# Two-layer transformer trunk with windowed pooling, differential attention and squared-ReLU MLPs

A Trainium2 kernel in raw Bass, and a series of changes to it. Each change is traced through the code, then its result is given.

The kernel runs five engine programs side by side, ordered by explicit semaphores. Weights arrive in strips of eight halves through four `raw` slots on the sync queue; the scalar engine writes a rounded copy to `w_hi`, the vector engine writes the remainder to `w_lo`, and the tensor engine forms each product from three matmuls (hi by hi, hi by lo, lo by hi). In the first layer, `bands` turns the normalised `x_norm` into windowed sums in the PSUM banks `T`, the vector engine scales them into `pooled`, and they are split into `b_hi` and `b_lo` as operands for the pooling weights. Products land in the `PAIR` or `X` banks, and those of the pooling, attention-output and MLP-output weights are added to the residual `h`. Attention, whose constants (identity, mask, rotary tables) lie in `keep`, and two MLPs looping with `Fori` over strips follow.

## The inputs

The reference program's inputs, by name, type and shape:

~~~text
x: float32 [1, 256, 2048]
mix_norm: float32 [2, 2048]
mlp_norm: float32 [2, 2048]
pool_w: float32 [1, 4, 512, 512]
pool_scale: float32 [1, 2048]
kv_norm: float32 [2048]
w_kv: float32 [2048, 4096]
w_q: float32 [1, 2048, 2048]
lam: float32 [1, 4, 128]
subln: float32 [1, 256]
w_o: float32 [1, 2048, 2048]
w_mlp_in: float32 [2, 2048, 8192]
w_mlp_out: float32 [2, 8192, 2048]
final_norm: float32 [2048]
~~~

## The kernel

This version passes the check below. Parts that the changes do not touch are left out, as marked.

~~~python
import math
from contextlib import ExitStack
import numpy as np
import concourse.bass as bass
from concourse import mybir
F32 = mybir.dt.float32
F32R = mybir.dt.float32r
ACT = mybir.ActivationFunctionType
ALU = mybir.AluOpType
AX = mybir.AxisListType
P = 128
D = 2048
SEQ = 256
TB = SEQ // P
FF = 4 * D
SW = 512
NG = D // SW
HALVES = 2 * NG
RAW = 4
HEADS = 8
HD = 128
VD = 256
PAIRS = HEADS // 2
ROT = HD // 4
CHUNK = 64
WINDOWS = (2, 4, 8, 16)
EPS = 1e-6
SM_SCALE = HD ** -0.5
LAM_INIT = 0.8 - 0.6 * math.exp(-0.3 * 1)
MASKED = -3.0e38
NJ = FF // SW
S_POOL = 0
S_MLP = (1, 1 + 2 * NJ + 3 * PAIRS + PAIRS)
S_KV = 1 + 2 * NJ
S_Q = S_KV + 2 * PAIRS
S_O = S_Q + PAIRS
STRIPS = S_MLP[1] + 2 * NJ
H_POOL = 0
H_MLP = (NG, NG + NG * NJ + NG * PAIRS)
H_O = NG + NG * NJ
R_H = {0: 0, 1: NG + NJ}
R_U = {0: NG}
R_K = R_H[1] + NG
ATT = []
for _t in range(1, PAIRS + 3):
    if _t - 1 < PAIRS:
        ATT.append(("q", _t - 1))
    if _t - 3 >= 0:
        ATT.append(("o", _t - 3))
R_ATT = {what: R_K + PAIRS + n for n, what in enumerate(ATT)}
R_H[2] = R_K + PAIRS + len(ATT)
R_U[1] = R_H[2] + NG
X_H = {0: 0, 1: NG + NJ}
X_U = {0: NG}
X_O = X_H[1] + NG
X_H[2] = X_O + PAIRS
X_U[1] = X_H[2] + NG
C_IDENT, C_MASK, C_COS, C_SIN = 0, P, P + 384, P + 384 + TB * 4 * ROT
C_END = C_SIN + TB * 4 * ROT
C_BAND, C_COUNT = 0, 4 * 384
C_POOL_END = C_COUNT + 4 * SEQ
DVE_PIECES = [(0, slice(0, D // 2)), (0, slice(D // 2, D)), (1, slice(D // 2, D))]
ACT_PIECES = [(1, slice(0, D // 2))]
G_MIX, G_MLP, G_KV, G_SUB, G_ROWS = 0, 32, 64, 80, 82
def shape_constants():
    keep = np.zeros((P, C_END), np.float32)
    keep[:, C_IDENT:C_IDENT + P] = np.eye(P, dtype=np.float32)
    mask = np.zeros((P, 384), np.float32)
    mask[:CHUNK, CHUNK:P] = MASKED
    mask[:CHUNK, P + 192:P + 256] = MASKED
    keep[:, C_MASK:C_MASK + 384] = mask
    pos = np.arange(SEQ, dtype=np.float32)
    freq = np.float32(500000.0) ** (-np.arange(0, ROT, 2, dtype=np.float32) / np.float32(ROT))
    ang = (pos[:, None] * freq[None, :]).astype(np.float32)
    cos, sin = np.cos(ang.astype(np.float64)), np.sin(ang.astype(np.float64))
    cc = np.concatenate([cos, cos], 1).reshape(TB, P, 1, ROT)
    ss = np.concatenate([-sin, sin], 1).reshape(TB, P, 1, ROT)
    for at, tab in ((C_COS, cc), (C_SIN, ss)):
        full = np.broadcast_to(tab, (TB, P, 4, ROT)).transpose(1, 0, 2, 3)
        keep[:, at:at + TB * 4 * ROT] = full.reshape(P, -1).astype(np.float32)
    pool = np.zeros((P, C_POOL_END), np.float32)
    t = np.arange(SEQ)[:, None]
    s = np.arange(SEQ)[None, :]
    for g, w in enumerate(WINDOWS):
        count = np.minimum(np.arange(SEQ) + 1, w)
        band = ((t <= s) & (t > s - w)).astype(np.float32) - np.diag(count).astype(np.float32)
        pool[:, C_BAND + g * 384:C_BAND + g * 384 + 256] = band[:P]
        pool[:, C_BAND + g * 384 + 256:C_BAND + (g + 1) * 384] = band[P:, P:]
        pool[:, C_COUNT + g * SEQ:C_COUNT + (g + 1) * SEQ] = (np.float32(1) / count.astype(np.float32))[None]
    return keep, pool
def trunk(nc, x, mix_norm, mlp_norm, pool_w, pool_scale, kv_norm, w_kv, w_q, lam, subln, w_o,
          w_mlp_in, w_mlp_out, final_norm, keep_consts, pool_consts, out):
    with ExitStack() as ctx:
        def sb(name, shape, dt=F32, scope=ctx):
            return scope.enter_context(nc.sbuf_tensor(name, shape, dt))
        def sem(name):
            return ctx.enter_context(nc.semaphore(name))
# ... lines 98 to 132 left out
        scratch = sb("scratch", [P, 10752])
        def place(at, *shape):
            n = int(np.prod(shape))
            ap = scratch[:, at:at + n]
            if len(shape) == 2:
                ap = ap.rearrange("p (a b) -> p a b", b=shape[1])
            if len(shape) == 3:
                ap = ap.rearrange("p (a b c) -> p a b c", b=shape[1], c=shape[2])
            return ap
# ... lines 142 to 158 left out
        psum = [ctx.enter_context(nc.psum_tensor(f"bank{i}", [P, 512], F32)) for i in range(8)]
        X = psum[0:2]
        PAIR = (psum[2:4], psum[4:6])
        T = psum[6:8]
# ... lines 163 to 188 left out
        pooled_hi = sem("pooled_hi")
        pooled_lo = sem("pooled_lo")
        scaled_done = sem("scaled_done")
        relu_done = sem("relu_done")
# ... lines 193 to 218 left out
        stored = sem("stored")
        def a_tile(kt):
            return (a_hi0[:, kt, :], a_lo0[:, kt, :]) if kt < 8 else (a_hi1[:, kt - 8, :], a_lo1[:, kt - 8, :])
        def b_tile(kt):
            return b_hi[:, kt, :], b_lo[:, kt, :]
        def o_tile(t, c):
            return a_tile(4 * t + c) if t < 2 else b_tile(4 * (t - 2) + c)
        U_FIRST, U_LAST = 8, 12
        block = ctx.enter_context(nc.Block())
        @block.sync
        def _(sp):
            def load_strip(s, source, first=False):
                for n in range(HALVES):
                    if not (first and n < RAW):
                        sp.wait_ge(lo_ready, s * HALVES + n - RAW + 1)
                    sp.dma_start(raw[:, n % RAW], source(n // 2, n % 2)).then_inc(raw_landed[n % RAW], 16)
            in_view = w_mlp_in.rearrange("l (c p) n -> l p c n", p=P)
            out_view = w_mlp_out.rearrange("l (c p) n -> l p c n", p=P)
            kv_view = w_kv.rearrange("(c p) n -> p c n", p=P)
            q_view = w_q.rearrange("l (c p) n -> l p c n", p=P)
            o_view = w_o.rearrange("l (c p) n -> l p c n", p=P)
            pool_view = pool_w.rearrange("l g (c p) n -> l g p c n", p=P)
            def in_rows(view, col):
                return lambda g, hf: view[:, 4 * g + 2 * hf:4 * g + 2 * hf + 2, bass.ds(col, SW)]
            def out_rows(view, j):
                return lambda g, hf: view[:, bass.ds(4 * j + 2 * hf, 2), SW * g:SW * (g + 1)]
            def load_mlp(layer):
                s0 = S_MLP[layer]
                load_strip(s0, in_rows(in_view[layer], 0))
                load_strip(s0 + 1, in_rows(in_view[layer], SW))
                with nc.sync.Fori(1, NJ - 1) as j:
                    load_strip(s0 + 2 * j, out_rows(out_view[layer], j - 1))
                    load_strip(s0 + 2 * j + 1, in_rows(in_view[layer], (j + 1) * SW))
                load_strip(s0 + 2 * NJ - 2, out_rows(out_view[layer], NJ - 2))
                load_strip(s0 + 2 * NJ - 1, out_rows(out_view[layer], NJ - 1))
            for tb in range(TB):
                sp.dma_start(h[:, tb, :], x[0, tb * P:(tb + 1) * P, :]).then_inc(x_landed[tb], 16)
            sp.dma_start(pool_keep, pool_consts).then_inc(pool_landed, 16)
            load_strip(S_POOL, lambda g, hf: pool_view[0, g][:, 2 * hf:2 * hf + 2, :], first=True)
            load_mlp(0)
            with nc.sync.Fori(0, PAIRS) as j:
                load_strip(S_KV + 2 * j, in_rows(kv_view, j * SW))
                load_strip(S_KV + 2 * j + 1, in_rows(kv_view, j * SW + D))
            with nc.sync.Fori(0, PAIRS) as t:
                load_strip(S_Q + t, in_rows(q_view[0], t * SW))
            with nc.sync.Fori(0, PAIRS) as t:
                load_strip(S_O + t, out_rows(o_view[0], t))
            sp.wait_ge(o_done, 2 * PAIRS)
            sp.dma_start(final_row, final_norm.partition_broadcast(P)).then_inc(final_landed, 16)
            load_mlp(1)
            for i, (tb, cols) in enumerate(DVE_PIECES):
                sp.wait_ge(result_dve, i + 1)
                sp.dma_start(out[0, tb * P:(tb + 1) * P, cols], result[:, tb, cols]).then_inc(stored, 16)
            sp.wait_ge(stored, 16 * (len(DVE_PIECES) + len(ACT_PIECES)))
        @block.gpsimd
        def _(pool):
            nc.gpsimd.memset(neg_half[:], -0.5).then_inc(half_set, 1)
            pool.wait_ge(half_set, 1)
            def inv_rms(k):
                pool.wait_ge(mean_done, k + 1)
                nc.gpsimd.tensor_tensor(rms[:, k, :], mean[:, k, :], neg_half[:, 0:TB], ALU.pow).then_inc(rms_done, 1)
            for k in range(3):
# ... lines 281 to 287 left out
        def _(act):
            def split(s, g, first=False):
                for n in (2 * g, 2 * g + 1):
                    act.wait_ge(raw_landed[n % RAW], 16 * (2 * s + n // RAW + 1))
                    if not first:
                        act.wait_ge(pe_done, (s - 1) * HALVES + n + 1)
                    nc.scalar.activation(w_hi[:, n], raw[:, n % RAW], ACT.Copy).then_inc(hi_ready, 1)
            def h_squares(k, n, count):
                act.wait_ge(h_added, count)
                for tb in range(TB):
                    done = 1 + (k - 1) * TB * NG + n * TB + tb
                    if n > 0:
                        act.wait_ge(ssq_done, done - 1)
                    nc.scalar.activation(junk[:, tb] if k > 1 else x_norm[:, tb, n * SW:(n + 1) * SW],
                                         h[:, tb, n * SW:(n + 1) * SW], ACT.Square,
                                         accum_out=ssq[:, k, tb, n:n + 1]).then_inc(ssq_done, 1)
            def h_hi(k, n):
                if k == 0 and n == 0:
                    act.wait_ge(gains_ready, 1)
                for b in range(2):
                    act.wait_ge(t_ready, 2 * (R_H[k] + n) + b + 1)
                    for c in (2 * b, 2 * b + 1):
                        src = T[b][:, (c % 2) * SEQ:(c % 2 + 1) * SEQ]
                        kt = 4 * n + c
                        if k == 1:
                            nc.scalar.activation(b_tile(kt)[0], src, ACT.Copy, scale=gain[:, G_MIX + 16 + kt:G_MIX + 17 + kt])
                            col = G_KV + kt
                        else:
                            col = G_MLP + (16 if k == 2 else 0) + kt
                        last = nc.scalar.activation(a_tile(kt)[0], src, ACT.Copy, scale=gain[:, col:col + 1])
                    last.then_inc(t_hi, 1)
            def u_hi(j, layer, at):
                for b in range(2):
                    act.wait_ge(t_ready, 2 * (j + R_U[layer]) + b + 1)
                    nc.scalar.activation(b_hi[:, at + 2 * b:at + 2 * b + 2, :], T[b][:].rearrange("p (c t) -> p c t", c=2),
                                         ACT.Copy).then_inc(t_hi, 1)
            def u_relu(j, layer, s, banks):
                act.wait_ge(pe_done, s * HALVES + HALVES)
                for tb in range(TB):
                    nc.scalar.activation(relu[:, tb], banks[tb][:], ACT.Relu,
                                         scale=rms[:, 2 * layer + 1, tb:tb + 1]).then_inc(relu_done, 1)
# ... lines 329 to 340 left out
                        u_relu(1, layer, s0 + 1, X)
                    split(s0 + 2, g)
                    if g == 1:
                        u_hi(0, layer, U_FIRST)
                with nc.scalar.Fori(1, NJ - 1) as j:
                    for g in range(NG):
                        split(s0 + 2 * j + 1, g)
                    for g in range(NG):
                        if g == 3:
                            act.wait_ge(hidden_done, (j + NJ * layer + 1) * TB)
                            u_relu(j + 1, layer, s0 + 2 * j + 1, X)
                        split(s0 + 2 * j + 2, g)
                        if g == 1:
                            u_hi(j, layer, U_FIRST)
                for g in range(NG):
                    split(s0 + 2 * NJ - 1, g)
                    if g == 1:
                        u_hi(NJ - 1, layer, U_LAST)
                for g in range(NG):
                    if layer == 0:
                        split(s0 + 2 * NJ, g)
                    h_squares(k + 2, g, H_MLP[layer] + NG * (NJ - 1) + g + 1)
                    if layer == 0 and g >= 2:
                        h_hi(1, g - 2)
            act.dma_start(keep[:], keep_consts).then_inc(keep_landed, 16)
            act.dma_start(gain_rows[G_MIX:G_MIX + 32, :], mix_norm.rearrange("l (k p) -> (l k) p", p=P)).then_inc(gains_landed, 16)
            act.dma_start(gain_rows[G_MLP:G_MLP + 32, :], mlp_norm.rearrange("l (k p) -> (l k) p", p=P)).then_inc(gains_landed, 16)
            act.dma_start(gain_rows[G_KV:G_KV + 16, :], kv_norm.rearrange("(k p) -> k p", p=P)).then_inc(gains_landed, 16)
            act.dma_start(gain_rows[G_SUB:G_SUB + 2, :], subln.rearrange("l (k p) -> (l k) p", p=P)).then_inc(gains_landed, 16)
            act.wait_ge(x_landed[0], 16)
            nc.scalar.activation(x_norm[:, 0, :], h[:, 0, :], ACT.Square, accum_out=ssq[:, 0, 0, 0:1]).then_inc(ssq_done, 1)
            act.dma_start(scale_row, pool_scale.rearrange("l d -> (l d)").partition_broadcast(P)).then_inc(scale_landed, 16)
            act.wait_ge(rms_done, 1)
            for n in range(NG):
                for tb in range(TB):
                    cols = slice(n * SW, (n + 1) * SW)
                    nc.scalar.activation(x_norm[:, tb, cols], h[:, tb, cols], ACT.Copy,
                                         scale=rms[:, 0, tb:tb + 1]).then_inc(x_normed, 1)
            split(0, 0, first=True)
            def pooled_to_hi(n):
                for c in range(4):
                    act.wait_ge(pooled_done, 4 * n + c + 1)
                    nc.scalar.activation(b_tile(4 * n + c)[0], pooled[:, c % 2], ACT.Copy).then_inc(pooled_hi, 1)
            pooled_to_hi(0)
            split(0, 1, first=True)
            pooled_to_hi(1)
            split(0, 2, first=True)
            split(0, 3, first=True)
            for g in range(NG):
                if g + 2 < NG:
                    pooled_to_hi(g + 2)
                split(1, g)
                h_squares(1, g, H_POOL + g + 1)
                if g >= 2:
                    h_hi(0, g - 2)
            mlp(0)
            def kq_copy(i, s, r):
                act.wait_ge(pe_done, s * HALVES + HALVES)
                act.wait_ge(t_ready, r)
                for tb in range(TB):
                    nc.scalar.activation(kq[:, tb], PAIR[i][tb][:], ACT.Copy, scale=rms[:, 2, tb:tb + 1]).then_inc(kq_out, 1)
            for g in range(NG):
                if g == 3:
                    act.wait_ge(rms_done, 3)
                    kq_copy(0, S_KV, 2 * R_K)
                split(S_KV + 1, g)
                if g < 2:
# ... lines 408 to 417 left out
            def exps(t, hcs):
                for hc in hcs:
                    act.wait_ge(bias_done, 2 * t + hc // 2 + 1)
                    for qb in range(2):
                        cols = slice(0, 128) if qb == 0 else slice(128, 384)
                        nc.scalar.activation(probs[:, hc, cols], probs[:, hc, cols], ACT.Exp,
                                             bias=row_bias[:, t, 2 * hc + qb:2 * hc + qb + 1], scale=SM_SCALE,
                                             accum_out=row_sum[:, t, 2 * hc + qb:2 * hc + qb + 1]).then_inc(exp_done, 1)
# ... lines 426 to 462 left out
            for i, (tb, cols) in enumerate(ACT_PIECES):
                nc.scalar.activation(result[:, tb, cols], result[:, tb, cols], ACT.Copy, scale=rms[:, 4, tb:tb + 1]).then_inc(result_act, 1)
                act.wait_ge(result_act, i + 1)
                act.dma_start(out[0, tb * P:(tb + 1) * P, cols], result[:, tb, cols]).then_inc(stored, 16)
        @block.vector
        def _(dve):
            def split(s, g):
                for n in (2 * g, 2 * g + 1):
                    dve.wait_ge(hi_ready, s * HALVES + n + 1)
                    nc.vector.tensor_tensor(w_lo[:, n], raw[:, n % RAW], w_hi[:, n].bitcast(F32), ALU.subtract).then_inc(lo_ready, 1)
            def norm_mean(k):
                dve.wait_ge(ssq_done, 1 + k * TB * NG)
                if k:
                    nc.vector.tensor_reduce(ssum[:, k, :], ssq[:, k], AX.X, ALU.add).then_inc(sum_done, 1)
                    dve.wait_ge(sum_done, k)
                src = ssum[:, k, :] if k else ssq[:, 0, :, 0]
                nc.vector.tensor_scalar(mean[:, k, :], src, 1.0 / D, EPS, ALU.mult, ALU.add).then_inc(mean_done, 1)
            def h_lo(k, n):
                for b in range(2):
# ... lines 482 to 494 left out
                    last.then_inc(t_taken, 1)
            def u_lo(j, layer, at):
                for b in range(2):
                    dve.wait_ge(t_hi, 2 * (j + X_U[layer]) + b + 1)
                    tiles = slice(at + 2 * b, at + 2 * b + 2)
                    nc.vector.tensor_tensor(b_lo[:, tiles, :], T[b][:].rearrange("p (c t) -> p c t", c=2),
                                            b_hi[:, tiles, :].bitcast(F32), ALU.subtract).then_inc(t_taken, 1)
            def u_square(j, layer, banks):
                for tb in range(TB):
                    dve.wait_ge(relu_done, (j + NJ * layer) * TB + tb + 1)
                    nc.vector.scalar_tensor_tensor(hidden[:, tb], banks[tb][:], rms[:, 2 * layer + 1, tb:tb + 1], relu[:, tb],
                                                   ALU.mult, ALU.mult).then_inc(hidden_done, 1)
            def h_add(s, g):
                dve.wait_ge(pe_done, s * HALVES + 2 * g + 2)
                cols = slice(g * SW, (g + 1) * SW)
                for tb in range(TB):
                    last = nc.vector.tensor_tensor(h[:, tb, cols], PAIR[g % 2][tb][:], h[:, tb, cols], ALU.add)
                last.then_inc(h_added, 1)
            def mlp(layer):
# ... lines 514 to 542 left out
                for g in range(NG):
                    h_add(s0 + 2 * NJ - 1, g)
                    if layer == 1:
                        cols = slice(g * SW, (g + 1) * SW)
                        dve.wait_ge(final_landed, 16)
                        dve.wait_ge(h_added, H_MLP[1] + NG * (NJ - 1) + g + 1)
                        for tb in range(TB):
                            last = nc.vector.tensor_tensor(result[:, tb, cols], h[:, tb, cols], final_row[:, cols], ALU.mult)
                        last.then_inc(gained, 1)
                    if s0 + 2 * NJ < STRIPS:
                        split(s0 + 2 * NJ, g)
                        if g >= 2:
                            h_lo(1, g - 2)
            dve.wait_ge(x_landed[1], 16)
            nc.vector.tensor_tensor_reduce(x_norm[:, 1, :], h[:, 1, :], h[:, 1, :], 1.0, 0.0, ALU.mult, ALU.add,
                                           ssq[:, 0, 1, 0:1]).then_inc(x_squared, 1)
            dve.wait_ge(x_squared, 1)
            norm_mean(0)
            dve.wait_ge(gains_turned, 1)
            nc.vector.tensor_copy(gain[:], X[0][:, 0:G_ROWS]).then_inc(gains_ready, 1)
            dve.wait_ge(gains_ready, 1)
            nc.vector.tensor_scalar(sub_gain[:], gain[:, G_SUB:G_SUB + 2], 1.0 - LAM_INIT, None, ALU.mult).then_inc(gains_ready, 1)
            dve.wait_ge(pool_landed, 16)
            def pooled_parts(n):
                for b in range(2):
                    dve.wait_ge(band_done, 2 * n + b + 1)
                    for c in (2 * b, 2 * b + 1):
                        kt = 4 * n + c
                        if kt >= 2:
                            dve.wait_ge(pooled_lo, kt - 1)
                        nc.vector.scalar_tensor_tensor(pooled[:, c % 2], T[b][:, (c % 2) * SEQ:(c % 2 + 1) * SEQ],
                                                       gain[:, G_MIX + kt:G_MIX + kt + 1],
                                                       pool_keep[:, C_COUNT + n * SEQ:C_COUNT + (n + 1) * SEQ],
                                                       ALU.mult, ALU.mult).then_inc(pooled_done, 1)
                    for c in (2 * b, 2 * b + 1):
                        kt = 4 * n + c
                        dve.wait_ge(pooled_hi, kt + 1)
                        nc.vector.tensor_tensor(b_tile(kt)[1], pooled[:, c % 2], b_tile(kt)[0].bitcast(F32), ALU.subtract).then_inc(pooled_lo, 1)
            split(0, 0)
            pooled_parts(0)
            split(0, 1)
            pooled_parts(1)
            split(0, 2)
            split(0, 3)
            dve.wait_ge(scale_landed, 16)
            for g in range(NG):
                if g + 2 < NG:
                    pooled_parts(g + 2)
                dve.wait_ge(pe_done, 2 * g + 2)
                if g:
                    dve.wait_ge(h_added, g)
                cols = slice(g * SW, (g + 1) * SW)
                for tb in range(TB):
                    nc.vector.tensor_tensor(scaled[:, tb], PAIR[g % 2][tb][:], scale_row[:, cols], ALU.mult).then_inc(scaled_done, 1)
                for tb in range(TB):
                    dve.wait_ge(scaled_done, TB * g + tb + 1)
                    last = nc.vector.tensor_tensor(h[:, tb, cols], scaled[:, tb], h[:, tb, cols], ALU.add)
                last.then_inc(h_added, 1)
                split(1, g)
                if g >= 2:
                    h_lo(0, g - 2)
            norm_mean(1)
            mlp(0)
            norm_mean(2)
            def rope(i):
                dve.wait_ge(kq_out, (i + 1) * TB)
                heads = kq.rearrange("p b (c d) -> p b c d", d=HD)
                cos = keep[:, C_COS:C_COS + TB * 4 * ROT].rearrange("p (b c d) -> p b c d", b=TB, d=ROT)
                sin = keep[:, C_SIN:C_SIN + TB * 4 * ROT].rearrange("p (b c d) -> p b c d", b=TB, d=ROT)
                hr = ROT // 2
                nc.vector.tensor_tensor(rope_a, heads[:, :, :, 0:ROT], cos, ALU.mult).then_inc(rope_parts, 1)
                nc.vector.tensor_tensor(rope_b[:, :, :, 0:hr], heads[:, :, :, hr:ROT], sin[:, :, :, 0:hr], ALU.mult).then_inc(rope_parts, 1)
                nc.vector.tensor_tensor(rope_b[:, :, :, hr:ROT], heads[:, :, :, 0:hr], sin[:, :, :, hr:ROT], ALU.mult).then_inc(rope_parts, 1)
                dve.wait_ge(rope_parts, (i + 1) * 3)
                nc.vector.tensor_tensor(heads[:, :, :, 0:ROT], rope_a, rope_b, ALU.add).then_inc(rope_done, 1)
            def v_out(j):
                dve.wait_ge(pe_done, (j * 2 + S_KV + 2) * HALVES)
                for tb in range(TB):
                    last = nc.vector.tensor_scalar(v[:, tb, bass.ds(j * SW, SW)], PAIR[1][tb][:], rms[:, 2, tb:tb + 1], None, ALU.mult)
                last.then_inc(v_done, 1)
            def k_turned(j):
                for b in range(2):
                    dve.wait_ge(t_ready, 2 * (j + R_K) + b + 1)
                    nc.vector.tensor_copy(k_t[:, bass.ds(j * 4 + 2 * b, 2), :], T[b][:].rearrange("p (c t) -> p c t", c=2)).then_inc(t_taken, 1)
# ... lines 627 to 650 left out
            QB = (slice(0, 128), slice(128, 384))
            def negative_lambda():
                dve.wait_ge(lam_landed, 16)
                for i in range(2):
                    nc.vector.tensor_tensor_reduce(lam_rows[:, i, :], lam_in[:, 2 * i, :], lam_in[:, 2 * i + 1, :], 1.0, 0.0,
                                                   ALU.mult, ALU.add, lam_dots[:, i:i + 1]).then_inc(lam_dot, 1)
                dve.wait_ge(lam_exped, 1)
                nc.vector.scalar_tensor_tensor(lam_neg[:], lam_exp[:, 1:2], -LAM_INIT, lam_exp[:, 0:1], ALU.add, ALU.subtract).then_inc(lam_ready, 1)
            def maxima(t, half):
                for hc in (2 * half, 2 * half + 1):
                    dve.wait_ge(scores_done, 4 * t + hc + 1)
                    for qb in range(2):
                        nc.vector.tensor_tensor_reduce(probs[:, hc, QB[qb]], X[hc % 2][:, QB[qb]],
                                                       keep[:, C_MASK + QB[qb].start:C_MASK + QB[qb].stop], 1.0, -3.4e38,
                                                       ALU.add, ALU.max, row_max[:, t, 2 * hc + qb:2 * hc + qb + 1]).then_inc(max_done, 1)
                dve.wait_ge(max_done, 8 * t + 4 * half + 4)
                nc.vector.tensor_scalar(row_bias[:, t, 4 * half:4 * half + 4], row_max[:, t, 4 * half:4 * half + 4],
                                        -SM_SCALE, None, ALU.mult).then_inc(bias_done, 1)
            def differences(t):
# ... lines 670 to 676 left out
                for hh in range(2):
                    for qb in range(2):
                        at = 4 * hh + 2 + qb
                        nc.vector.tensor_scalar(probs[:, 2 * hh + 1, QB[qb]], probs[:, 2 * hh + 1, QB[qb]],
                                                row_lam[:, t, at:at + 1], None, ALU.mult).then_inc(second_scaled, 1)
                for hh in range(2):
                    for qb in range(2):
# ... lines 684 to 733 left out
            for tb, cols in DVE_PIECES:
                nc.vector.tensor_scalar(result[:, tb, cols], result[:, tb, cols], rms[:, 4, tb:tb + 1], None, ALU.mult).then_inc(result_dve, 1)
        @block.tensor
        def _(pe):
            ident = keep[:, C_IDENT:C_IDENT + P]
            def group(s, g, tiles, banks, start, stop):
                for hf in range(2):
                    n = 2 * g + hf
                    pe.wait_ge(lo_ready, s * HALVES + n + 1)
                    for kk in range(2):
                        hi, lo = tiles[2 * hf + kk]
                        begin = start and hf == 0 and kk == 0
                        end = stop and hf == 1 and kk == 1
                        for tb in range(TB):
                            tok = slice(tb * P, (tb + 1) * P)
                            nc.tensor.matmul(banks[tb][:], hi[:, tok], w_hi[:, n, kk, :], start=begin, stop=False)
                            nc.tensor.matmul(banks[tb][:], hi[:, tok], w_lo[:, n, kk, :], start=False, stop=False)
                            last = nc.tensor.matmul(banks[tb][:], lo[:, tok], w_hi[:, n, kk, :], start=False, stop=end)
                    last.then_inc(pe_done, 1)
            def in_group(s, g, tile, banks):
                group(s, g, [tile(4 * g + c) for c in range(4)], banks, g == 0, g == 3)
            def turn(r, source, first=False):
                for b in range(2):
                    if first:
                        pe.wait_ge(pooled_done, 4 * NG - 2 + 2 * b)
                    else:
                        pe.wait_ge(t_taken, (r - 1) * 2 + b + 1)
                    for c in (2 * b, 2 * b + 1):
                        for tb in range(TB):
                            at = (c % 2) * SEQ + tb * P
                            last = nc.tensor.transpose(T[b][:, at:at + P], source(tb, c), ident)
                    last.then_inc(t_ready, 1)
            def turn_h(k, n, count):
                pe.wait_ge(h_added, count)
                turn(R_H[k] + n, lambda tb, c: h[:, tb, n * SW + c * P:n * SW + (c + 1) * P], first=(k == 0 and n == 0))
            def turn_u(j, layer):
                pe.wait_ge(hidden_done, (j + NJ * layer + 1) * TB)
                turn(j + R_U[layer], lambda tb, c: hidden[:, tb, c * P:(c + 1) * P])
            def out_strip(s, at, layer, j, hooks):
                pe.wait_ge(t_taken, (j + R_U[layer]) * 2 + 2)
                for g in range(NG):
                    pe.wait_ge(h_added, j * NG + (H_MLP[layer] + g - 1))
                    group(s, g, [b_tile(at + c) for c in range(4)], PAIR[g % 2], True, True)
                    hooks(g)
            def mlp(layer):
# ... lines 779 to 789 left out
                for g in range(NG):
                    in_group(s0 + 1, g, a_tile, X)
                    if g == 1:
                        turn_u(0, layer)
                with nc.tensor.Fori(1, NJ - 1) as j:
                    out_strip(s0 + 2 * j, U_FIRST, layer, j - 1, lambda g: None)
                    pe.wait_ge(hidden_done, (j + NJ * layer + 1) * TB)
                    for g in range(NG):
                        in_group(s0 + 2 * j + 1, g, a_tile, X)
                        if g == 1:
                            turn_u(j, layer)
                out_strip(s0 + 2 * NJ - 2, U_FIRST, layer, NJ - 2, lambda g: turn_u(NJ - 1, layer) if g == 1 else None)
                done = h0 + NG * (NJ - 1)
                out_strip(s0 + 2 * NJ - 1, U_LAST, layer, NJ - 1,
                          lambda g: turn_h(1, g - 2, done + g - 1) if g >= 2 and layer == 0 else None)
            pe.wait_ge(keep_landed, 16)
            pe.wait_ge(gains_landed, 64)
            nc.tensor.transpose(X[0][:, 0:G_ROWS], gain_rows[0:G_ROWS, :], ident[0:G_ROWS, 0:G_ROWS]).then_inc(gains_turned, 1)
            def bands(n):
                pe.wait_ge(x_normed, TB * (n + 1))
                for b in range(2):
                    if n:
                        pe.wait_ge(pooled_done, 4 * n - 2 + 2 * b)
                    for c in (2 * b, 2 * b + 1):
                        cols = slice((4 * n + c) * P, (4 * n + c + 1) * P)
                        at = (c % 2) * SEQ
                        band = C_BAND + n * 384
                        nc.tensor.matmul(T[b][:, at:at + SEQ], x_norm[:, 0, cols], pool_keep[:, band:band + 256],
                                         start=True, stop=False, skip_group_check=True)
                        last = nc.tensor.matmul(T[b][:, at + P:at + SEQ], x_norm[:, 1, cols], pool_keep[:, band + 256:band + 384],
                                                start=False, stop=True, skip_group_check=True)
                    last.then_inc(band_done, 1)
            pe.wait_ge(pool_landed, 16)
            bands(0)
            bands(1)
            for g in range(NG):
                pe.wait_ge(pooled_lo, 4 * (g + 1))
                if g >= 2:
                    pe.wait_ge(h_added, g - 1)
                group(S_POOL, g, [b_tile(4 * g + c) for c in range(4)], PAIR[g % 2], True, True)
                if g + 2 < NG:
                    bands(g + 2)
                else:
                    turn_h(0, g - 2, g - 1)
            mlp(0)
            kq4 = lambda tb, c: kq[:, tb, c * HD:(c + 1) * HD]
            def kv_pair(j, first):
                if first:
                    pe.wait_ge(h_added, H_O - 1)
                else:
                    pe.wait_ge(kq_out, j * TB)
                for g in range(NG):
                    if first:
                        pe.wait_ge(t_taken, 2 * (R_H[1] + g) + 2)
                    in_group(S_KV + 2 * j, g, a_tile, PAIR[0])
                    if first and g < 2:
                        turn_h(1, g + 2, H_O - NG + g + 3)
                if first:
                    pe.wait_ge(h_added, H_O)
                else:
                    pe.wait_ge(v_done, j)
                for g in range(NG):
                    in_group(S_KV + 2 * j + 1, g, a_tile, PAIR[1])
                    if g == 1:
                        pe.wait_ge(rope_done, j + 1)
                        turn(j + R_K, kq4)
            kv_pair(0, True)
            with nc.tensor.Fori(1, PAIRS) as j:
                kv_pair(j, False)
            def scores(t, hc):
                k = k_t[:, 4 * t + hc, :]
                nc.tensor.matmul(X[hc % 2][:, 0:128], q_t[:, hc, 0:P], k[:, 0:P], start=True, stop=True)
                nc.tensor.matmul(X[hc % 2][:, 128:384], q_t[:, hc, P:SEQ], k, start=True, stop=True).then_inc(scores_done, 1)
            def attention(t, g):
                if g == 0 and 0 <= t - 1 < PAIRS:
                    pe.wait_ge(rope_done, PAIRS + t)
                    turn(R_ATT[("q", t - 1)], kq4)
                if g == 0 and 0 <= t - 2 < PAIRS:
# ... lines 868 to 873 left out
                    for hh in range(2):
                        for i in range(3):
                            cols = slice(i * P, (i + 1) * P)
                            last = nc.tensor.transpose(X[hh][:, cols], probs[:, 2 * hh, cols], ident)
                        last.then_inc(diff_turned, 1)
                if g in (1, 2) and 0 <= t - 1 < PAIRS:
# ... lines 880 to 893 left out
                if g == 3 and 0 <= t - 2 < PAIRS:
# ... lines 895 to 897 left out
                    for hh in range(2):
                        cols = slice((2 * u + hh) * VD, (2 * u + hh + 1) * VD)
                        nc.tensor.matmul(X[hh][:, 0:VD], attn_t[:, hh, 0:P], v[:, 0, cols], start=True, stop=True)
                        nc.tensor.matmul(X[hh][:, VD:2 * VD], attn_t[:, hh, P:2 * P], v[:, 0, cols], start=True, stop=False)
                        nc.tensor.matmul(X[hh][:, VD:2 * VD], attn_t[:, hh, 2 * P:3 * P], v[:, 1, cols], start=False, stop=True).then_inc(pv_done, 1)
            for t in range(2 * PAIRS):
                s = S_Q + t
# ... lines 905 to 923 left out
_INS = ["x", "mix_norm", "mlp_norm", "pool_w", "pool_scale", "kv_norm", "w_kv", "w_q", "lam", "subln",
        "w_o", "w_mlp_in", "w_mlp_out", "final_norm"]
def kernel(**inputs):
    import concourse.bacc as bacc
    from concourse.bass_utils import run_bass_kernel_spmd
    nc = bacc.Bacc("TRN2", target_bir_lowering=False, num_devices=1)
    arrays = {f"in_{n}": np.ascontiguousarray(inputs[n]) for n in _INS}
    arrays["keep_consts"], arrays["pool_consts"] = shape_constants()
    args = [nc.dram_tensor(n, a.shape, mybir.dt.from_np(a.dtype), kind="ExternalInput").ap() for n, a in arrays.items()]
    out = nc.dram_tensor("out", (1, SEQ, D), F32, kind="ExternalOutput").ap()
    trunk(nc, *args, out)
    return run_bass_kernel_spmd(nc, [arrays], core_ids=[0]).results[0]["out"]
~~~

## The check

Each version is built for the chip and then run in the instruction-level simulator with its race detector on. The run must end, and the outputs must be finite and agree with the reference within bounds. A version can fail by a data race (a PSUM bank conflict among them), a semaphore race, a deadlock, NaN or inf, wrong values, a read of memory that it has not written, or a refusal by the build. The simulator fills memory that was never written with NaN and refuses most reads of bytes that still belong to an earlier tile.

## Change 1, to the kernel above

~~~diff
--- before.py
+++ after.py
@@ -253,6 +253,7 @@
                 load_strip(s0 + 2 * NJ - 1, out_rows(out_view[layer], NJ - 1))
             for tb in range(TB):
                 sp.dma_start(h[:, tb, :], x[0, tb * P:(tb + 1) * P, :]).then_inc(x_landed[tb], 16)
+            sp.dma_start(keep[:], keep_consts).then_inc(keep_landed, 16)
             sp.dma_start(pool_keep, pool_consts).then_inc(pool_landed, 16)
             load_strip(S_POOL, lambda g, hf: pool_view[0, g][:, 2 * hf:2 * hf + 2, :], first=True)
             load_mlp(0)
@@ -362,7 +363,6 @@
                     h_squares(k + 2, g, H_MLP[layer] + NG * (NJ - 1) + g + 1)
                     if layer == 0 and g >= 2:
                         h_hi(1, g - 2)
-            act.dma_start(keep[:], keep_consts).then_inc(keep_landed, 16)
             act.dma_start(gain_rows[G_MIX:G_MIX + 32, :], mix_norm.rearrange("l (k p) -> (l k) p", p=P)).then_inc(gains_landed, 16)
             act.dma_start(gain_rows[G_MLP:G_MLP + 32, :], mlp_norm.rearrange("l (k p) -> (l k) p", p=P)).then_inc(gains_landed, 16)
             act.dma_start(gain_rows[G_KV:G_KV + 16, :], kv_norm.rearrange("(k p) -> k p", p=P)).then_inc(gains_landed, 16)
@@ -376,7 +376,8 @@
                     cols = slice(n * SW, (n + 1) * SW)
                     nc.scalar.activation(x_norm[:, tb, cols], h[:, tb, cols], ACT.Copy,
                                          scale=rms[:, 0, tb:tb + 1]).then_inc(x_normed, 1)
-            split(0, 0, first=True)
+                if n == 1:
+                    split(0, 0, first=True)
             def pooled_to_hi(n):
                 for c in range(4):
                     act.wait_ge(pooled_done, 4 * n + c + 1)
~~~

The load of `keep` moves from the scalar queue to the sync queue, and `split(0, 0, first=True)` moves inside the `x_norm` loop, after its second column block. Two things are to be checked: whether every reader of `keep` is still ordered after its load through `keep_landed`, and whether the moved `split` can complete without any `x_normed` increment that now follows it.

The line `sp.dma_start(keep[:], keep_consts).then_inc(keep_landed, 16)` replaces the scalar queue's load, so one transfer still brings `keep_landed` to 16, and the full 16 means its data has landed. The tensor block first executes `pe.wait_ge(keep_landed, 16)`, ahead of every use of `ident`. The vector engine reads tables and mask in `rope` and `maxima`, behind `dve.wait_ge(gains_turned, 1)`; the transpose raising `gains_turned` is itself behind the `keep_landed` wait. These reads all follow the load.

The moved `split` handles halves 0 and 1. With `first=True` it skips `pe_done` and waits for `raw_landed[0]` and `raw_landed[1]` at 16. The sync queue issues those loads after `x`, `keep` and `pool_keep`, and `if not (first and n < RAW):` spares them any wait.

Four `x_normed` increments precede the split, enough for `bands(0)` at 2 and `bands(1)` at 4. The four after it serve `bands(2)` and `bands(3)`, called later; the split waits on `raw_landed` alone, so it needs none of them.

Verdict: it passes the check.

Result: the version passed the check.

## Change 2, on top of change 1

~~~diff
--- before.py
+++ after.py
@@ -24,6 +24,7 @@
 ROT = HD // 4
 CHUNK = 64
 WINDOWS = (2, 4, 8, 16)
+REACH = P + max(WINDOWS)
 EPS = 1e-6
 SM_SCALE = HD ** -0.5
 LAM_INIT = 0.8 - 0.6 * math.exp(-0.3 * 1)
@@ -379,9 +380,9 @@
                 if n == 1:
                     split(0, 0, first=True)
             def pooled_to_hi(n):
-                for c in range(4):
-                    act.wait_ge(pooled_done, 4 * n + c + 1)
-                    nc.scalar.activation(b_tile(4 * n + c)[0], pooled[:, c % 2], ACT.Copy).then_inc(pooled_hi, 1)
+                for b in range(2):
+                    act.wait_ge(pooled_done, 4 * n + 2 * b + 2)
+                    nc.scalar.activation(b_hi[:, 4 * n + 2 * b:4 * n + 2 * b + 2, :], pooled, ACT.Copy).then_inc(pooled_hi, 1)
             pooled_to_hi(0)
             split(0, 1, first=True)
             pooled_to_hi(1)
@@ -567,18 +568,18 @@
             def pooled_parts(n):
                 for b in range(2):
                     dve.wait_ge(band_done, 2 * n + b + 1)
+                    if 2 * n + b:
+                        dve.wait_ge(pooled_lo, 2 * n + b)
                     for c in (2 * b, 2 * b + 1):
                         kt = 4 * n + c
-                        if kt >= 2:
-                            dve.wait_ge(pooled_lo, kt - 1)
                         nc.vector.scalar_tensor_tensor(pooled[:, c % 2], T[b][:, (c % 2) * SEQ:(c % 2 + 1) * SEQ],
                                                        gain[:, G_MIX + kt:G_MIX + kt + 1],
                                                        pool_keep[:, C_COUNT + n * SEQ:C_COUNT + (n + 1) * SEQ],
                                                        ALU.mult, ALU.mult).then_inc(pooled_done, 1)
-                    for c in (2 * b, 2 * b + 1):
-                        kt = 4 * n + c
-                        dve.wait_ge(pooled_hi, kt + 1)
-                        nc.vector.tensor_tensor(b_tile(kt)[1], pooled[:, c % 2], b_tile(kt)[0].bitcast(F32), ALU.subtract).then_inc(pooled_lo, 1)
+                    tiles = slice(4 * n + 2 * b, 4 * n + 2 * b + 2)
+                    dve.wait_ge(pooled_done, 4 * n + 2 * b + 2)
+                    dve.wait_ge(pooled_hi, 2 * n + b + 1)
+                    nc.vector.tensor_tensor(b_lo[:, tiles, :], pooled, b_hi[:, tiles, :].bitcast(F32), ALU.subtract).then_inc(pooled_lo, 1)
             split(0, 0)
             pooled_parts(0)
             split(0, 1)
@@ -815,7 +816,7 @@
                         cols = slice((4 * n + c) * P, (4 * n + c + 1) * P)
                         at = (c % 2) * SEQ
                         band = C_BAND + n * 384
-                        nc.tensor.matmul(T[b][:, at:at + SEQ], x_norm[:, 0, cols], pool_keep[:, band:band + 256],
+                        nc.tensor.matmul(T[b][:, at:at + REACH], x_norm[:, 0, cols], pool_keep[:, band:band + REACH],
                                          start=True, stop=False, skip_group_check=True)
                         last = nc.tensor.matmul(T[b][:, at + P:at + SEQ], x_norm[:, 1, cols], pool_keep[:, band + 256:band + 384],
                                                 start=False, stop=True, skip_group_check=True)
@@ -824,7 +825,7 @@
             bands(0)
             bands(1)
             for g in range(NG):
-                pe.wait_ge(pooled_lo, 4 * (g + 1))
+                pe.wait_ge(pooled_lo, 2 * (g + 1))
                 if g >= 2:
                     pe.wait_ge(h_added, g - 1)
                 group(S_POOL, g, [b_tile(4 * g + c) for c in range(4)], PAIR[g % 2], True, True)
~~~

The pooled split into `b_hi` and `b_lo` works on pairs of tiles with rescaled semaphore counts, and the first band matmul covers `REACH` columns. Two things are to be checked: whether every wait on `pooled_done`, `pooled_hi` and `pooled_lo` covers the tiles its engine touches next, and whether the columns of `T[b]` past `REACH` receive exactly the second matmul's product.

Number the pairs m = 2n + b, 0 to 7. The vector engine fills both halves of `pooled`, raising `pooled_done` to 2m + 2. The scalar engine waits for that count, writes `b_hi` tiles 2m and 2m + 1, and raises `pooled_hi` to m + 1. The subtraction waits for both counts and raises `pooled_lo` to m + 1. Pair m refills `pooled` once `pooled_lo` is m, after both reads of pair m − 1. The tensor engine's `2 * (g + 1)` covers m = 2g + 1, so tiles through 4g + 3. `bands` waits for 4n − 2 + 2b, both earlier reads of `T[b]`.

`REACH` is 144. With t at most 127 and w at most 16, `t > s - w` ends at s = 142, so the dropped columns are zeros. The Trainium skill's page "PSUM — Partial Sum Buffer" states that a first matmul (`start=True`) clears the whole bank's written bits and keeps its data. The second matmul therefore adds on columns 128 to 143 and overwrites 144 to 255 with exactly its product.

Verdict: it passes the check.

Result: the version passed the check.

## Change 3, on top of change 2

~~~diff
--- before.py
+++ after.py
@@ -816,7 +816,7 @@
                         cols = slice((4 * n + c) * P, (4 * n + c + 1) * P)
                         at = (c % 2) * SEQ
                         band = C_BAND + n * 384
-                        nc.tensor.matmul(T[b][:, at:at + REACH], x_norm[:, 0, cols], pool_keep[:, band:band + REACH],
+                        nc.tensor.matmul(T[b][:, at:at + SEQ], x_norm[:, 0, cols], pool_keep[:, band:band + 256],
                                          start=True, stop=False, skip_group_check=True)
                         last = nc.tensor.matmul(T[b][:, at + P:at + SEQ], x_norm[:, 1, cols], pool_keep[:, band + 256:band + 384],
                                                 start=False, stop=True, skip_group_check=True)
~~~

The first band matmul goes back from `REACH` columns to the full 256, with the paired `pooled` handling kept. Two things are to be checked: whether `pool_keep` holds zeros in the first band block from column `REACH` on, so that `T[b]` accumulates the same sums, and whether the wider write into `T[b]` comes after the reads that `pooled_done` counts.

In `shape_constants` the first band block is `band[:P]`, rows t from 0 to 127. An entry is nonzero only where `t > s - w`, and w is at most 16, so s ends at 142; the subtracted diagonal lies below column 128. Columns 144 to 255 of each block in `pool_keep` are zeros. The wider matmul puts zero there and sets the written bits, and the second matmul, from column 128 with `start=False`, adds its product. The start for the other half clears bits and not data, as the Trainium skill's page "PSUM — Partial Sum Buffer" states, so the finished half survives. The sums are the same.

For n above 0, `bands` waits for `pooled_done` at 4n − 2 + 2b before writing `T[b]`. The vector engine raises that semaphore once per tile as it reads `T[b]`, and its pair (n − 1, b) ends at 4(n − 1) + 2b + 2, the same number. Both 256-column halves have then been read, so the full-width write comes after its readers.

Verdict: it passes the check.

Result: the version passed the check.

## Change 4, to the kernel above

~~~diff
--- before.py
+++ after.py
@@ -253,6 +253,7 @@
                 load_strip(s0 + 2 * NJ - 1, out_rows(out_view[layer], NJ - 1))
             for tb in range(TB):
                 sp.dma_start(h[:, tb, :], x[0, tb * P:(tb + 1) * P, :]).then_inc(x_landed[tb], 16)
+            sp.dma_start(keep[:], keep_consts).then_inc(keep_landed, 16)
             sp.dma_start(pool_keep, pool_consts).then_inc(pool_landed, 16)
             load_strip(S_POOL, lambda g, hf: pool_view[0, g][:, 2 * hf:2 * hf + 2, :], first=True)
             load_mlp(0)
@@ -362,7 +363,6 @@
                     h_squares(k + 2, g, H_MLP[layer] + NG * (NJ - 1) + g + 1)
                     if layer == 0 and g >= 2:
                         h_hi(1, g - 2)
-            act.dma_start(keep[:], keep_consts).then_inc(keep_landed, 16)
             act.dma_start(gain_rows[G_MIX:G_MIX + 32, :], mix_norm.rearrange("l (k p) -> (l k) p", p=P)).then_inc(gains_landed, 16)
             act.dma_start(gain_rows[G_MLP:G_MLP + 32, :], mlp_norm.rearrange("l (k p) -> (l k) p", p=P)).then_inc(gains_landed, 16)
             act.dma_start(gain_rows[G_KV:G_KV + 16, :], kv_norm.rearrange("(k p) -> k p", p=P)).then_inc(gains_landed, 16)
~~~

The load of `keep` moves from the scalar queue to the sync queue, between the loads of `x` and `pool_keep`. Two things are to be checked: whether all reads of `keep` are ordered after the moved load by `keep_landed`, and whether the loads behind it on the sync queue are still awaited through their own semaphores, `pool_landed` and `raw_landed`.

One load of `keep` is removed from the scalar block and one is placed in the sync block, both with `.then_inc(keep_landed, 16)`, so one transfer still supplies 16. The tensor block's first executed line is `pe.wait_ge(keep_landed, 16)`, ahead of every transpose through `ident`. The first transpose raises `gains_turned`, for which the vector engine waits before `rope` reads the cosine and sine columns and `maxima` the mask. These reads are ordered after the load.

Behind it, `pool_keep` raises `pool_landed`, and both the tensor and vector engines wait for 16 there before using bands or counts. Raw half n raises `raw_landed[n % RAW]`, and the scalar engine waits for `16 * (2 * s + n // RAW + 1)`: 16 for halves 0 to 3 of strip 0, 32 for halves 4 to 7. Half 4 is issued after `lo_ready` reaches 1, when half 0 has landed and been consumed, so one slot's counts never mix. Each load is awaited through its own count, wherever `keep` stands in the queue.

Verdict: it passes the check.

Result: the version passed the check.

## Change 5, to the kernel above

~~~diff
--- before.py
+++ after.py
@@ -823,7 +823,7 @@
             bands(0)
             bands(1)
             for g in range(NG):
-                pe.wait_ge(pooled_lo, 4 * (g + 1))
+                pe.wait_ge(pooled_lo, 2 * (g + 1))
                 if g >= 2:
                     pe.wait_ge(h_added, g - 1)
                 group(S_POOL, g, [b_tile(4 * g + c) for c in range(4)], PAIR[g % 2], True, True)
~~~

The tensor engine's wait on `pooled_lo` before each pooling group changes from `4 * (g + 1)` to `2 * (g + 1)`. Two things are to be checked: whether the new count implies that all four `b_lo` tiles of group `g` are written before `group` reads them, and whether `bands(g + 2)` and `turn_h` write `T` only after its earlier contents are read.

The vector engine raises `pooled_lo` once per tile, as the last line of `pooled_parts` shows, so for g = 0 the new wait for 2 covers tiles 0 and 1. `group` reads `b_tile(0)` to `b_tile(3)`. Its second half, `hf` = 1, begins with tile 2 after waiting only for `lo_ready` at 2, which `split(0, 0)` raises before `pooled_parts(0)` starts.

The scalar engine writes `b_hi` tile 2 once `pooled_done` is 3 and raises `pooled_hi` to 3. `pooled_lo` at 2 proves only `pooled_hi` at 2. The earlier wait in `bands(1)` for `pooled_done` at 4 proves that `pooled` was filled, not that the scalar engine has converted it. The matmul `hi[:, tok]` by `w_hi` therefore reads `b_hi` tile 2 with its write unordered: a data race. Tile 3 and `b_lo` tiles 2 and 3 are equally exposed, but are read later.

For `T`, `bands` still waits for 4n − 2 + 2b and the first `turn` for 14 and 16 on `pooled_done`, so those overwrites stay ordered.

Verdict: it fails with a data race.

Result: the version failed with a data race.

~~~text
RaceCondition: Single-core race (core 0)
READ(b_hi) without proper synchronization with prior op WRITE(b_hi) which is Activation instruction #20, but this READ is only synchronized with Activation instructions through #19.
Prior Instruction I-849 : ACT Activation wait:S[pooled_done]>=3 out=[dt.float32r@b_hi_set+512:[[4096, 128], [1, 256]]] in=[dt.float32@scratch_set+8704:[[10752, 128], [1, 256]], 0, 1, 0] func=ActivationFunctionType.Copy  update:S[pooled_hi]++1
Current Instruction I-3414 :  PE Matmult wait:S[lo_ready]>=2 out=[dt.float32@bank2_set:[[512, 128], [1, 512]]] in=[dt.float32r@w_hi_set+1024:[[8192, 128], [1, 512]], dt.float32r@b_hi_set+512:[[4096, 128], [1, 128]]] start_tensor_calc=False stop_tensor_calc=False tile_size=(128, 128) tile_position=(0, 0) 
~~~
